# A change to a kernel

A Trainium2 kernel in Tile. Each change is traced through the code before it is run; then its result is given, and at the end why.

## The inputs

From the reference program:

~~~python
D_MODEL = 2048
BATCH = 1
SEQ = 512
DEPTH = 2
N_A_LAYERS = DEPTH // 2
N_B_LAYERS = DEPTH - N_A_LAYERS
SSM_WIDTH = D_MODEL // 2
SSM_GROUP = 16
SSM_GROUPS = SSM_WIDTH // SSM_GROUP
SSM_STATE = 64
DT_MIN = 0.001
DT_MAX = 0.1
N_HEADS = 16
HEAD_DIM = 128
N_KV_HEADS = 4
HEADS_PER_KV = N_HEADS // N_KV_HEADS
ATTN_WIDTH = N_HEADS * HEAD_DIM
KV_WIDTH = N_KV_HEADS * HEAD_DIM
N_BRANCH = 3
CMP_BLOCK = 32
CMP_STRIDE = 16
SEL_BLOCK = 64
N_SELECT = 16
WINDOW = 512
Q_BLOCK = 64
B_IN_WIDTH = ATTN_WIDTH * (1 + N_BRANCH) + N_BRANCH * N_HEADS
LN_EPS = 1e-5
DEEPNORM_ALPHA = (2 * DEPTH) ** 0.25
DEEPNORM_BETA = (8 * DEPTH) ** -0.25
MASK_VALUE = -1e30
FORCE_SCORE = 1e6
kernel_name = "yoco_s5_nsa_deepnorm_trunk"
~~~

The reference program's inputs, by name, type and shape:

~~~text
x: float32 [1, 512, 2048]
a_w_in: float32 [1, 2048, 2048]
a_lam_re: float32 [1, 64, 64]
a_lam_im: float32 [1, 64, 64]
a_log_dt: float32 [1, 64]
a_b_re: float32 [1, 64, 64, 16]
a_b_im: float32 [1, 64, 64, 16]
a_c_re: float32 [1, 64, 16, 64]
a_c_im: float32 [1, 64, 16, 64]
a_d: float32 [1, 1024]
a_w_glu: float32 [1, 1024, 1024]
a_b_glu: float32 [1, 1024]
a_w_out: float32 [1, 1024, 2048]
kv_w: float32 [2048, 3072]
cmp_pos_k: float32 [32, 128]
cmp_w1_k: float32 [4096, 128]
cmp_w2_k: float32 [128, 128]
cmp_pos_v: float32 [32, 128]
cmp_w1_v: float32 [4096, 128]
cmp_w2_v: float32 [128, 128]
b_w_in: float32 [1, 2048, 8240]
b_w_out: float32 [1, 2048, 2048]
ln_g: float32 [2, 2048]
ln_b: float32 [2, 2048]
~~~

## The kernel

This version passes the check below. Parts that the changes do not touch are left out, as marked.

~~~python
import math
from collections import deque
from contextlib import ExitStack
import numpy as np
import concourse.bass as bass
import concourse.tile as tile
from concourse import mybir
from concourse.masks import make_identity
F32 = mybir.dt.float32
F32R = mybir.dt.float32r
I32 = mybir.dt.int32
AF = mybir.ActivationFunctionType
OP = mybir.AluOpType
AX = mybir.AxisListType
PSUM = bass.MemoryType.PSUM
DRAM = bass.MemoryType.DRAM
T = 512
D = 2048
KD = D // 128
E = 1024
KE = E // 128
G = 64
GP = 8
L = 8
NCH = T // L
NH = 16
NKV = 4
ALPHA = 4.0 ** 0.25
LN_EPS = 1e-5
NEG = -1e30
MAGIC = 12582912.0
class Weights:
    RAW, HL = 3, 3
    def __init__(self, nc, pool, units):
        self.nc, self.pool, self.units = nc, pool, units
        self.extra, self.side, self.whole = {}, {}, set()
        self.pool_units = set()
        self.by_dma = set()
        self.raw, self.hl = {}, {}
        self.nd = self.ns = 0
    def _dma(self):
        i = self.nd
        ap = self.units[i]
        t = self.pool.tile([128, 1024], F32, tag="wr", name="wr", bufs=self.RAW)
        n = ap.shape[1]
        self.nc.sync.dma_start(t[:, :n], ap)
        self.raw[i] = t
        self.nd += 1
    def _split(self):
# ... lines 50 to 52 left out
        if i in self.side:
            pool, k = self.side[i]
            t = pool.tile([128, k, 2 * (n // k)], F32R, name="wside")
# ... lines 56 to 62 left out
        pool, tag, bufs = self.extra.get(i, (self.pool, "", self.HL))
        hl = pool.tile([128, 2, 1024], F32R, tag="hl" + tag, name="hl", bufs=bufs)
# ... lines 65 to 74 left out
    def ahead(self, i, loads=RAW - 1):
        i = min(i, len(self.units) - 1)
        while self.ns <= i:
            while self.nd <= min(self.ns + loads, len(self.units) - 1):
                self._dma()
            self._split()
        while self.nd <= min(self.ns + loads, len(self.units) - 1):
            self._dma()
    def get(self, i, ahead=2, loads=RAW - 1):
        self.ahead(i + ahead, loads)
        return self.hl.pop(i)
class Background:
    def __init__(self, lanes, in_turn=False):
        self.order = (lambda i: i) if in_turn else (lambda i: self.ready[i])
        self.lanes = [deque() for _ in range(lanes)]
        self.ready = [0] * lanes
        self.now = 0
    def add(self, lane, gen):
        self.lanes[lane].append(gen)
    def advance(self, lane):
        q, ended = self.lanes[lane], False
        while q:
            try:
                gap = next(q[0])
            except StopIteration:
                q.popleft()
                ended = True
                continue
            if gap is False:
                return ended
            self.ready[lane] = self.now + (GAP if gap is None else gap)
            return True
        return ended
    def step(self):
        for lane in sorted(range(len(self.lanes)), key=self.order):
            if self.advance(lane):
                return True
        return False
    def tick(self, n=3, most=1):
        self.now += n
        for lane in sorted(range(len(self.lanes)), key=self.order):
            if self.ready[lane] <= self.now and self.advance(lane):
                most -= 1
                if not most:
                    return
    def drain(self):
        while self.step():
            pass
        assert not any(self.lanes)
GAP = 18
REST = 21
GS = (12, 24, 24, 24, 24, 21, 24)
GC = (18, 18, 18)
GV = (24, 24, 24, 24, 24, 24)
LANES = (0, 2, 3, 1)
TICK = (3, 1)
def emit(tc, A, out):
    nc = tc.nc
    V, S, P, PE, SP = nc.vector, nc.scalar, nc.gpsimd, nc.tensor, nc.sync
    units, index = [], {}
    def add_units(name, ap, lo=0):
        for i in range(ap.shape[0]):
            index[name, i] = len(units)
            units.append(ap[i])
# ... lines 139 to 160 left out
    with ExitStack() as top:
        const = top.enter_context(tc.tile_pool(name="const", reuse_waits="tile", bufs=1))
        wp = top.enter_context(tc.tile_pool(name="wp", reuse_waits="tile", bufs=1))
        xp = top.enter_context(tc.tile_pool(name="xp", reuse_waits="tile", bufs=1))
        dram = top.enter_context(tc.tile_pool(name="dram", bufs=1, space=DRAM))
        W = Weights(nc, wp, units)
# ... lines 167 to 169 left out
        sz_d = dram.tile([KE, 128, T], F32, name="sz_d")
        x1_d = dram.tile([4, 128, D], F32, name="x1_d")
        y_d = dram.tile([NH, 128, T], F32, name="y_d")
# ... lines 173 to 179 left out
        with ExitStack() as sc:
            y.pool = sc.enter_context(tc.tile_pool(name="yr", reuse_waits="tile", bufs=5, side="right"))
            project_out(c, sc, index["b_w_out"], OUT1, NH, y.h, y.l, y.prep, x1_d, A["ln_g"][1], A["ln_b"][1], out, False)
class Core:
    def __init__(self, tc, A, W, index, const, xp):
        self.tc, self.nc, self.A, self.W, self.index, self.xp = tc, tc.nc, A, W, index, xp
        self.ident = const.tile([128, 128], F32, name="ident")
        make_identity(self.nc, self.ident)
    def mm3(self, o, sh, sl, mh, ml, start, stop):
        PE = self.nc.tensor
        PE.matmul(o, sh, mh, start=start, stop=False)
        PE.matmul(o, sh, ml, start=False, stop=False)
        PE.matmul(o, sl, mh, start=False, stop=stop)
    def split(self, src, h, l):
        self.nc.scalar.copy(h, src)
        self.nc.vector.tensor_tensor(l, src, h.bitcast(F32), OP.subtract)
def horner(V, out, x, c):
    V.tensor_scalar(out, x, c[-1], None, OP.mult)
    for k in range(len(c) - 2, -1, -1):
        V.scalar_tensor_tensor(out, out, c[k], x, OP.add, OP.mult)
# ... lines 200 to 250 left out
def paced(gen, gap):
    for _ in gen:
        yield gap
PAD = 16 * (L - 1)
class S5:
    def __init__(self, c, sc, gT, bg):
        tc = c.tc
        self.bg, self.U = bg, {}
        self.u_d = c.dram.tile([8, GP, 16, L, NCH], F32, name="u_d")
        self.y_d = c.dram.tile([8, L, 16, GP, NCH], F32, name="ys_d")
        self.c, self.tc, self.nc, self.A, self.ident, self.gT = c, tc, tc.nc, c.A, c.ident, gT
        self.p1 = sc.enter_context(tc.tile_pool(name="s5p", reuse_waits="tile", bufs=1, side="right"))
        self.tb = sc.enter_context(tc.tile_pool(name="s5t", reuse_waits="tile", bufs=1, side="right"))
        self.ps = sc.enter_context(tc.tile_pool(name="s5ps", reuse_waits="tile", bufs=1, space=PSUM, side="right"))
# ... lines 265 to 268 left out
        self.k_d = c.dram.tile([8, GP, 16, PAD + 128], F32, name="k_d")
        zero = self.tb.tile([64, PAD], F32, tag="ta", name="zero")
# ... lines 271 to 273 left out
    def load(self, ct):
        if ct >= 8 or ct in self.raw:
            return
        raw = self.tb.tile([128, 4, GP, 16], F32, tag="raw", name="raw", bufs=2)
        self.nc.gpsimd.dma_start(raw, self.A["bc"][ct])
        dk = self.tb.tile([16, GP, 16], F32, tag="dk", name="dk", bufs=2)
        self.nc.gpsimd.dma_start(dk, self.A["d"][ct].partition_broadcast(16))
        self.raw[ct] = raw, dk
    def params(self):
        nc, A, p1 = self.nc, self.A, self.p1
        V, S, P, SP = nc.vector, nc.scalar, nc.gpsimd, nc.sync
        scratch = self.tb.tile([128, 18, G], F32, tag="W1", name="scratch", bufs=2)
        pw = self.tb.tile([128, 17 * G], F32, tag="tb", name="pw")
        slot = iter(range(18))
        def new(nm):
            return scratch[:, next(slot)]
# ... lines 290 to 294 left out
        sg = p1.tile([128, 1], F32, name="sg")
# ... lines 296 to 309 left out
        self.load(0)
        self.bg.add(2, self.turns(cs, sn, e, ld, dt, x, th, new("tf"), new("tg")))
        yield
        X = pw[:, 512:].rearrange("p (g n) -> p g n", n=9)
        Y = p1.tile([128, G, 9], F32, name="Y")
        Xs = p1.tile([128, G, 9], F32, name="Xs")
# ... lines 316 to 328 left out
        cr = p1.tile([128, G], F32, name="cr")
        sci = p1.tile([128, G], F32, name="sci")
# ... lines 331 to 361 left out
        m8 = p1.tile([128, G], F32, name="m8")
# ... lines 363 to 367 left out
    def turns(self, cs, sn, c, u0, u1, u2, u3, d, e):
        P, p1 = self.nc.gpsimd, self.p1
        RB = p1.tile([128, 2, G, 8], F32, name="RB")
        RA = p1.tile([128, 2, G, 4], F32, name="RA")
# ... lines 372 to 398 left out
        t = self.tb.tile([128, 2, G, 8], F32, tag="rt1", name="rtmp")
        def turn(Co, So, C, Sn, cn, sn_, t):
            P.tensor_tensor(t[:, 0], Sn, sn_, OP.mult)
            P.tensor_tensor(t[:, 1], C, sn_, OP.mult)
            P.tensor_tensor(Co, C, cn, OP.mult)
            P.tensor_tensor(Co, Co, t[:, 0], OP.subtract)
            P.tensor_tensor(So, Sn, cn, OP.mult)
            P.tensor_tensor(So, So, t[:, 1], OP.add)
# ... lines 407 to 416 left out
        self.nsb = p1.tile([128, G, 8], F32, name="nsb")
        P.tensor_scalar(self.nsb, RB[:, 1], -1.0, None, OP.mult)
        self.turned = True
        yield 1
    def rotation(self, ct):
        V, S, tb = self.nc.vector, self.nc.scalar, self.tb
        gs = slice(ct * GP, ct * GP + GP)
        M = NCH // 2
        CS = tb.tile([128, 2, GP, NCH], F32, tag="CS", name="CS")
        t = tb.tile([128, 2, GP, M], F32, tag="rt1", name="rt1")
        sh = [128, GP, 4, 8]
        ca, sa = (self.RA[:, i, gs].unsqueeze(3).to_broadcast(sh) for i in range(2))
        cb, sb, nsb = (z[:, gs].unsqueeze(2).to_broadcast(sh) for z in (self.RB[:, 0], self.RB[:, 1], self.nsb))
        late = CS[:, :, :, M:]
        for o, p, q in ((late[:, 0], ca, cb), (late[:, 1], sa, cb), (t[:, 0], sa, nsb), (t[:, 1], ca, sb)):
            V.tensor_tensor(o.rearrange("p g (a b) -> p g a b", a=4), p, q, OP.mult)
        V.tensor_tensor(late, late, t, OP.add)
        yield
        for i in range(2):
            S.mul(CS[:, i, :, :M], late[:, i, :, ::-1], (1.0, -1.0)[i])
        self.rot[ct] = CS[:, 0], CS[:, 1]
        yield
    def tables(self, ct):
        nc, tb = self.nc, self.tb
        V, S, P, PE, SP = nc.vector, nc.scalar, nc.gpsimd, nc.tensor, nc.sync
        gs = slice(ct * GP, ct * GP + GP)
        t = {}
        def new(nm, shape, bufs=1, tag=None):
            t[nm] = tb.tile([128] + shape, F32, tag=tag or nm, name=nm, bufs=bufs)
            return t[nm]
        self.load(ct)
        raw, dk = self.raw.pop(ct)
        R1, R2, D1, D2 = (raw[:, i] for i in range(4))
        sh = [128, GP, 16]
        cr = self.cr[:, gs].unsqueeze(2).to_broadcast(sh)
        sci = self.sci[:, gs].unsqueeze(2).to_broadcast(sh)
        B1, B2 = new("B1", [GP, 16]), new("B2", [GP, 16])
        ta, tb_ = new("ta", [GP, 9, 16]), new("tb", [GP, 9, 16])
        u, v = ta[:, :, 0], tb_[:, :, 0]
        V.tensor_tensor(u, R1, cr, OP.mult)
        V.tensor_tensor(v, R2, sci, OP.mult)
        V.tensor_tensor(B1, u, v, OP.add)
        V.tensor_tensor(u, R2, cr, OP.mult)
        V.tensor_tensor(v, R1, sci, OP.mult)
        V.tensor_tensor(B2, u, v, OP.subtract)
        B1s, B2s = new("B1s", [GP, 16]), new("B2s", [GP, 16])
        S.activation(B1s, B1, AF.Copy, scale=self.sg)
        S.activation(B2s, B2, AF.Copy, scale=self.sg)
        kd = tb.tile([16, GP, 16], F32, tag="kd", name="kd")
        V.tensor_tensor(kd, dk, self.ident[0:16, 0:16].unsqueeze(1).to_broadcast([16, GP, 16]), OP.mult)
        yield
        s9 = [128, GP, 9, 16]
        W1 = new("W1", [GP, 9, 16], 2)
        V.tensor_tensor(ta, self.Xs[:, gs].unsqueeze(3).to_broadcast(s9), D1.unsqueeze(2).to_broadcast(s9), OP.mult)
        yield
        V.tensor_tensor(tb_, self.Y[:, gs].unsqueeze(3).to_broadcast(s9), D2.unsqueeze(2).to_broadcast(s9), OP.mult)
        self.load(ct + 1)
        yield
        V.tensor_tensor(W1, ta, tb_, OP.subtract)
        yield
        Q, qb = (z[:, :, 0:8].rearrange("p g k c -> p g (k c)").rearrange("p g (c s) -> p g c s", s=L)
                 for z in (ta, tb_))
        s8 = [128, GP, 16, 8]
        V.tensor_tensor(Q, self.Xs[:, gs, 0:8].unsqueeze(2).to_broadcast(s8), B1s.unsqueeze(3).to_broadcast(s8), OP.mult)
        yield
        V.tensor_tensor(qb, self.Y[:, gs, 0:8].unsqueeze(2).to_broadcast(s8), B2s.unsqueeze(3).to_broadcast(s8), OP.mult)
        yield
        kp = tb.tile([16, GP, L, 16], F32, tag="kp", name="kp")
        kps = self.ps.tile([16, GP * 128], F32, tag="y", name="kps")
        for g in range(GP):
            PE.matmul(kps[:, g * 128:g * 128 + 128], B1[:, g], W1[:, g, 0:8], start=True, stop=True)
            if g == 3:
                yield
        S.copy(kp, kps.rearrange("p (g j c) -> p g j c", g=GP, j=L))
        yield
        V.tensor_tensor(Q, Q, qb, OP.subtract)
        yield
        V.tensor_tensor(kp[:, :, 0], kp[:, :, 0], kd, OP.add)
        SP.dma_start(self.k_d[ct, :, :, PAD:].rearrange("g c n -> c g n"), kp.rearrange("p g j c -> p g (j c)"))
        yield
        Tz = new("Tz", [GP, L, 16], 2)
        n = PAD + 128
        for g in range(GP):
            band = self.k_d[ct, g, 0, 0:128].unsqueeze(0)
            SP.dma_start(Tz[:, g].rearrange("p t c -> p (t c)"),
                         bass.AP(band.tensor, band.offset, [[n, 16], [16, L], [1, 128]]))
        Bst = new("Bst", [GP, 128])
        for half in range(2):
            qps = self.ps.tile([128, 4, 128], F32, tag="tp", name="qps", bufs=2)
            for g in range(4):
                PE.transpose(qps[:, g], Q[:, half * 4 + g].rearrange("p c s -> p (c s)"), self.ident)
            S.copy(Bst[:, half * 4:half * 4 + 4], qps)
        self.tab[ct] = t
        yield
    def bring(self, ct):
        SP = self.nc.sync
        yield 12
        while self.summed < ct - 2:
            yield False
        U = self.tb.tile([128, GP, NCH], F32, tag="U", name="U", bufs=2)
        SP.dma_start(U, self.u_d[ct].rearrange("g c s k -> (c s) g k"))
        self.U[ct] = U
        yield 2
    def land(self, ct):
        yield 12
        self.nc.sync.dma_start(self.gT[:, ct].rearrange("p (s k) -> p s k", s=L),
                                self.y_d[ct].rearrange("s c g k -> (c g) s k"))
        yield 12
        self.done = ct
        yield 2
    def apply(self, ct):
        nc, tb = self.nc, self.tb
        V, S, P, PE, SP = nc.vector, nc.scalar, nc.gpsimd, nc.tensor, nc.sync
        U, t = self.U.pop(ct), self.tab.pop(ct)
        C, Sn = self.rot.pop(ct)
        def turn(o, x, y, op):
            for i in (0, 64):
                V.tensor_tensor(o[i:i + 64], x[i:i + 64], y[64 - i:128 - i], op)
        s1 = self.ps.tile([128, GP, NCH], F32, tag="s1", name="s1", bufs=2)
        for g in range(GP):
            PE.matmul(s1[:, g], t["Bst"][:, g], U[:, g], start=True, stop=True)
            if g == 3:
                yield
        e1 = tb.tile([128, GP, NCH], F32, tag="e1", name="e1")
        e2 = tb.tile([128, GP, NCH], F32, tag="e2", name="e2")
        H = tb.tile([128, GP, NCH], F32, tag="H", name="H")
        M8 = tb.tile([128, GP, NCH], F32, tag="M8", name="M8")
        V.memset(M8[:, :, 0:1], 0.0)
        S.copy(M8[:, :, 1:], self.m8[:, ct * GP:ct * GP + GP].unsqueeze(2).to_broadcast([128, GP, NCH - 1]))
        yield
        V.tensor_tensor(e1, s1, C, OP.mult)
        V.tensor_tensor(e2, s1, Sn, OP.mult)
        turn(e1, e1, e2, OP.subtract)
        def fl(z):
            return z.rearrange("p g k -> p (g k)")
        V.tensor_tensor_scan(fl(H), fl(M8), fl(e1), 0.0, OP.mult, OP.add)
        yield
        n = NCH - 1
        V.memset(e1[:, :, 0:1], 0.0)
        V.tensor_tensor(e1[:, :, 1:], H[:, :, :n], C[:, :, :n], OP.mult)
        V.tensor_tensor(e2[:, :, 1:], H[:, :, :n], Sn[:, :, :n], OP.mult)
        turn(e1[:, :, 1:], e1[:, :, 1:], e2[:, :, 1:], OP.add)
        yield
        ys = self.ps.tile([128, GP, NCH], F32, tag="s1", name="yps", bufs=2)
        for g in range(GP):
            PE.matmul(ys[:, g], t["Tz"][:, g].rearrange("p t c -> p (t c)"), U[:, g], start=True, stop=False)
            PE.matmul(ys[:, g], t["W1"][:, g, 1:9].rearrange("p t c -> p (t c)"), e1[:, g], start=False, stop=True)
            if g % 2 and g < 7:
                yield
        self.summed = ct
        gy = tb.tile([128, GP, NCH], F32, tag="H", name="gy")
        S.activation(gy, ys, AF.Gelu_apprx_tanh)
        S.dma_start(self.y_d[ct].rearrange("s c g k -> (s c) g k"), gy)
        self.bg.add(2, self.land(ct))
        yield
    def chain(self):
        yield from paced(self.params(), PACE)
        t, p, r = self.tables(0), self.tables(1), self.rotation(0)
        for what in START:
            if what == "r":
                while not self.turned:
                    yield False
                next(r)
            elif what == "b":
                while not self.banks:
                    yield False
            elif what in "tp":
                next({"t": t, "p": p}[what])
            yield SLOT
        for ct in range(8):
            while ct not in self.U:
                yield False
            a = self.apply(ct)
            r = self.rotation(ct + 1) if ct < 7 else iter(())
            t = p
            p = self.tables(ct + 2) if ct < 6 else iter(())
            for step in CYCLE.split():
                for what in step:
                    next({"a": a, "t": t, "p": p, "r": r}[what], None)
                yield SLOT
XL_DVE = (0, 1, 10, 11, 12, 13, 14, 15)
TPACE = 2
PACE = 9
DMA_FROM = 9
EARLY = 2
ESPLIT = -4
UA = 1
SLOT = 3
START = 'ttttttb....ttttt.rprppp'
CYCLE = 'a a t a t a tt rt t ar t a a p a p ap p'
L0_TILES = [('u', 4), ('z', 0), ('u', 5), ('z', 1), ('u', 6), ('z', 2), ('z', 3), ('u', 7), ('z', 4), ('z', 5), ('z', 6), ('z', 7)]
def layer0_in(c, sc, sz_d):
    tc, nc, A, W, index, mm3, split = c.tc, c.nc, c.A, c.W, c.index, c.mm3, c.split
    V, S, P, PE, SP = nc.vector, nc.scalar, nc.gpsimd, nc.tensor, nc.sync
    xh = c.xp.tile([128, KD, T], F32R, tag="xh", name="xh")
    xl = c.xp.tile([128, KD, T], F32R, tag="xl", name="xl")
    left = ExitStack()
    g_p = left.enter_context(tc.tile_pool(name="gp", reuse_waits="tile", bufs=1))
    gT = g_p.tile([128, KE, T], F32, name="gT")
    pj = left.enter_context(tc.tile_pool(name="pj", reuse_waits="tile", bufs=2, space=PSUM))
    right = ExitStack()
    st = right.enter_context(tc.tile_pool(name="st", reuse_waits="tile", bufs=1, side="right"))
    bg = Background(3)
    s5 = S5(c, right, gT, bg)
    def z_out(n, ps):
        z = st.tile([128, T], F32, tag="z", name="z", bufs=2)
        S.activation(z, ps, AF.Tanh, scale=0.5)
        V.scalar_tensor_tensor(z, z, 1.0, ps, OP.add, OP.mult)
        SP.dma_start(sz_d[n], z)
    def u_out(n, ps):
        S.copy(gT[:, n].rearrange("p (s k) -> p s k", s=L), ps.rearrange("p (k s) -> p s k", s=L)[:, ::-1])
    def u_back(n):
        S.dma_start(s5.u_d[n].rearrange("g c s k -> (g c) (s k)"), gT[:, n])
        bg.add(1, s5.bring(n))
    def by_time(a):
        return a.rearrange("p (s k) -> p k s", s=L)
    def split_g(k):
        split(by_time(gT[:, k]), *(z.rearrange("p (k s) -> p k s", s=L) for z in gs[k]))
    spare = ("z", "z", "U", "U", "e1", "e2", "H")
    xr = {}
    def load_x(k):
        if k < KD:
            i = k % len(spare)
            pool = st if i < 2 else s5.tb
            xr[k] = pool.tile([128, T], F32, tag=spare[i], name="xr", bufs=spare.count(spare[i]))
            SP.dma_start(xr[k], A["xT"][k])
    bg.add(0, s5.chain())
    pss = [pj.tile([128, T], F32, tag="ps", name="ps") for _ in range(2)]
    pss += [s5.ps.tile([128, T], F32, tag="tp", name="ps", bufs=2) for _ in range(2)]
    load_x(0)
    W.ahead(0, 0)
    for k in (1, 2):
        load_x(k)
    for u, ks in enumerate([(0,), (1,)] + [(k, k + 1) for k in range(2, KD, 2)]):
        h, l = W.get(u, 0, 1)
        for k in ks:
            load_x(k + 3)
            x = xr.pop(k)
            S.copy(xh[:, k], x)
            (V if k in XL_DVE else P).tensor_tensor(xl[:, k], x, xh[:, k].bitcast(F32), OP.subtract)
            if k == ks[-1]:
                W.ahead(u + 1)
            for n in range(4):
                lo = 512 * (k - ks[0]) + 128 * n
                ns = slice(lo, lo + 128)
                mm3(pss[n], h[:, ns], l[:, ns], xh[:, k], xl[:, k], k == 0, k == KD - 1)
                bg.tick()
    for n in range(4):
        u_out(n, pss[n])
        if n == UA:
            W.ahead(10)
    for n in range(4):
        u_back(n)
    s5.banks = True
    gs = [tuple(g_p.tile([128, T], F32R, tag=f"g{k}{z}", name="g") for z in "hl") for k in range(EARLY)]
    for what in L0_TILES:
        if what == L0_TILES[ESPLIT]:
            for k in range(EARLY):
                split_g(k)
        ps = pj.tile([128, T], F32, tag="ps", name="ps")
        for u in range(2):
            h, l = W.get(index[what] + u, 1)
            for k in range(8):
                if k == 2:
                    W.ahead(index[what] + u + 2)
                kk = 8 * u + k
                ks = slice(k * 128, k * 128 + 128)
                mm3(ps, h[:, ks], l[:, ks], xh[:, kk], xl[:, kk], kk == 0, kk == 15)
                bg.tick(3, 2)
        n = what[1]
        if what[0] == "u":
            u_out(n, ps)
            u_back(n)
        else:
            z_out(n, ps)
    gh = c.xp.tile([128, KE, T], F32R, tag="xh", name="gh")
    gl = c.xp.tile([128, KE, T], F32R, tag="xl", name="gl")
    gs += [(gh[:, k], gl[:, k]) for k in range(EARLY, KE)]
    pss, hls = [], []
    for n in range(2):
        pss.append(pj.tile([128, T], F32, tag="ps", name="ps"))
        hls.append(W.get(index["w_glu", n], 1))
    for k in range(KE):
        while s5.done < k:
            bg.step()
        if k >= EARLY:
            split_g(k)
        for n in range(2):
            h, l = hls[n]
            ks = slice(k * 128, k * 128 + 128)
            mm3(pss[n], h[:, ks], l[:, ks], *gs[k], k == 0, k == KE - 1)
        bg.tick(6)
    bg.drain()
    right.close()
    c.first = c.scope.enter_context(tc.tile_pool(name="first", reuse_waits="tile", bufs=1, side="right")).tile([128, 2, T], F32, name="first")
    yscope = ExitStack()
    y_p = yscope.enter_context(tc.tile_pool(name="yp", reuse_waits="tile", bufs=1, side="right"))
    yh = y_p.tile([128, KE, T], F32R, name="yh")
    yl = y_p.tile([128, KE, T], F32R, name="yl")
    gt = left.enter_context(tc.tile_pool(name="gst", reuse_waits="tile", bufs=2))
    bias = gt.tile([128, KE], F32, name="bias", bufs=1)
    SP.dma_start(bias, A["b_glu"])
    S.activation(bias, bias, AF.Copy, scale=0.5)
    zs = {}
    def load_z(n):
        if n < KE:
            zs[n] = gt.tile([128, T], F32, tag="z", name="z", bufs=3)
            SP.dma_start(zs[n], sz_d[n])
    load_z(0)
    load_z(1)
    for n in range(KE):
        load_z(n + 2)
        if n < 2:
            ps = pss[n]
        else:
            h, l = W.get(index["w_glu", n])
            ps = pj.tile([128, T], F32, tag="ps", name="ps")
            for k in range(KE):
                ks = slice(k * 128, k * 128 + 128)
                mm3(ps, h[:, ks], l[:, ks], *gs[k], k == 0, k == KE - 1)
        z = zs.pop(n)
        zk = z.rearrange("p (k s) -> p k s", s=L)
        V.scalar_tensor_tensor(zk, zk, 0.25, by_time(gT[:, n]), OP.mult, OP.mult)
        sig = gt.tile([128, T], F32, tag="sig", name="sig")
        S.activation(sig, ps, AF.Tanh, scale=0.5, bias=bias[:, n:n + 1])
        V.scalar_tensor_tensor(sig, sig, 1.0, z, OP.add, OP.mult)
        split(sig, yh[:, n], yl[:, n])
    left.close()
    return yh, yl, yscope
OUT0 = [(cc, (0, 1, 2, 3)) for cc in range(4)]
OUT1 = [(cc, (0, 1, 2, 3)) for cc in range(4)]
def project_out(c, sc, u0, steps, K, yh, yl, prep, x_res, ln_g, ln_b, x_out, turn):
    tc, nc, W, mm3, split, ident = c.tc, c.nc, c.W, c.mm3, c.split, c.ident
    V, S, P, PE, SP = nc.vector, nc.scalar, nc.gpsimd, nc.tensor, nc.sync
    st = sc.enter_context(tc.tile_pool(name="ost", reuse_waits="tile", bufs=1))
    pj = sc.enter_context(tc.tile_pool(name="opj", reuse_waits="tile", bufs=6, space=PSUM))
    pt = sc.enter_context(tc.tile_pool(name="opt", reuse_waits="tile", bufs=2, space=PSUM))
    n_u = K // 2
    u1 = u0 + len(steps) * n_u
    for i in range(2):
        W.extra[u1 - 4 + i] = (st, "x", 2)
        if turn:
            W.extra[u1 + 1 + i] = (st, "x", 2)
    gb = st.tile([128, D], F32, name="gb")
    bb = st.tile([128, D], F32, name="bb")
    P.dma_start(gb, ln_g.partition_broadcast(128))
    P.dma_start(bb, ln_b.partition_broadcast(128))
    v = st.tile([128, 4, D], F32, name="v")
    stats = st.tile([128, 4, 4, 6], F32, name="stats")
    mv = st.tile([128, 4, 2], F32, name="mv")
    rs = st.tile([128, 4, 3], F32, name="rs")
    eps = st.tile([128, 1], F32, name="eps")
    P.memset(eps, LN_EPS)
    if turn:
        W.pool_units.update(u1 + i for i in OPOOL)
    res = {}
    xq = [(cc, t) for cc, ts in steps for t in ts]
    def load_res():
        if xq:
            cc, t = xq.pop(0)
            xr = st.tile([128, 512], F32, tag="xr", name="xr", bufs=3)
            SP.dma_start(xr, x_res[t, :, cc * 512:cc * 512 + 512])
            res[cc, t] = xr
    for _ in range(3):
        load_res()
    def add(cc, t, ps):
        cs = slice(cc * 512, cc * 512 + 512)
        V.scalar_tensor_tensor(v[:, t, cs], res.pop((cc, t)), ALPHA, ps, OP.mult, OP.add)
        V.bn_stats(stats[:, t, cc], v[:, t, cs])
        load_res()
    if turn:
        xh = c.xp.tile([128, KD, T], F32R, tag="xh", name="x1h")
        xl = c.xp.tile([128, KD, T], F32R, tag="xl", name="x1l")
    turned = [0] * 4
    fg = FG[turn]
    def finish(t):
        V.bn_aggr(mv[:, t], stats[:, t])
        r, q, nb = (rs[:, t, i:i + 1] for i in range(3))
        S.activation(r, mv[:, t, 1:2], AF.Sqrt, bias=eps)
        vs, gs, bs = ([z[:, cc * 512:cc * 512 + 512] for cc in range(4)] for z in (v[:, t], gb, bb))
        how = LN_HOW[turn][t]
        late = []
        early = [cc for cc in range(4) if how[cc] != "p"]
        for i, cc in enumerate(early):
            V.scalar_tensor_tensor(vs[cc], vs[cc], mv[:, t, 0:1], gs[cc], OP.subtract, OP.mult)
            if i % 2:
                yield fg[0]
            if i == (len(early) - 1 if turn else 1):
                V.reciprocal(r, r)
                V.tensor_scalar(q, mv[:, t, 1:2], LN_EPS, r, OP.add, OP.mult)
                V.tensor_scalar(q, q, r, -0.5, OP.mult, OP.mult)
                V.tensor_scalar(r, q, 1.5, r, OP.add, OP.mult)
                if "p" in how:
                    V.tensor_scalar(nb, mv[:, t, 0:1], r, -1.0, OP.mult, OP.mult)
        for cc in sorted(range(4), key=lambda cc: "pmd".index(how[cc])):
            if how[cc] == "d":
                V.scalar_tensor_tensor(vs[cc], vs[cc], r, bs[cc], OP.mult, OP.add)
            elif how[cc] == "m":
                S.activation(vs[cc], vs[cc], AF.Copy, scale=r)
                P.tensor_tensor(vs[cc], vs[cc], bs[cc], OP.add)
            else:
                S.activation(vs[cc], vs[cc], AF.Identity, scale=r, bias=nb)
                P.tensor_tensor(vs[cc], vs[cc], gs[cc], OP.mult)
                P.tensor_tensor(vs[cc], vs[cc], bs[cc], OP.add)
            if not turn:
                o = x_out[t, :, cc * 512:cc * 512 + 512]
                if how[cc] == "d":
                    SP.dma_start(o, vs[cc])
                elif POUT:
                    P.dma_start(o, vs[cc])
                else:
                    late.append((o, vs[cc]))
            yield fg[1]
        if not turn:
            for o, z in late:
                SP.dma_start(o, z)
            return
        SP.dma_start(x_out[t], v[:, t])
        yield fg[2]
        ts = slice(t * 128, t * 128 + 128)
        for cc in range(4):
            tp = pt.tile([128, 4, 128], F32, name="tp")
            for i in range(4):
                PE.transpose(tp[:, i], vs[cc][:, i * 128:i * 128 + 128], ident)
            h, l = (z[:, 4 * cc:4 * cc + 4, ts] for z in (xh, xl))
            S.copy(h, tp)
            yield fg[3]
            V.tensor_tensor(l, tp, h.bitcast(F32), OP.subtract)
            turned[t] += 1
    bg = Background(4, True)
    def done(cc, t, ps):
        add(cc, t, ps)
        if cc == 3:
            bg.add(t, finish(t))
            bg.advance(t)
    for step, (cc, tiles) in enumerate(steps):
        us = u0 + step * n_u
        ps = {t: pj.tile([128, 512], F32, tag="ps", name="ps") for t in tiles}
        def part(u, t, h, l):
            for k2 in range(2):
                k = 2 * u + k2
                ks = slice(k2 * 512, k2 * 512 + 512)
                ts = slice(t * 128, t * 128 + 128)
                mm3(ps[t], yh[:, k, ts], yl[:, k, ts], h[:, ks], l[:, ks], k == 0, k == K - 1)
                bg.tick(3, 2)
        last = 4 if step == len(steps) - 1 else 0
        for u in range(n_u - last):
            if step == 0 and u == 2:
                S.activation(rs[:, 0, 0:1], eps, AF.Sqrt)
            if step == 0:
                for k in range(2 * u + 2 if u else 0, min(2 * u + 4, K)):
                    prep(k)
            h, l = W.get(us + u)
            for t in tiles:
                part(u, t, h, l)
        if last:
            hl = [W.get(u1 - 4 + i, 3 - i) for i in range(4)]
        for t in tiles:
            for i in range(last):
                part(n_u - 4 + i, t, *hl[i])
                if t == 3 and turn:
                    W.ahead(u1 + i)
            done(cc, t, ps[t])
    if not turn:
        bg.drain()
        return
    ps = [pj.tile([128, T], F32, tag="ps", name="ps") for _ in range(2)]
    hl = [W.get(u1 + i, 3 - i) for i in range(4)]
    for half in range(2):
        ts = slice(256 * half, 256 * half + 256)
        while min(turned[2 * half:2 * half + 2]) < 4:
            bg.step()
        for n in range(2):
            for kk in range(KD):
                h, l = hl[2 * n + kk // 8]
                ks = slice(kk % 8 * 128, kk % 8 * 128 + 128)
                mm3(ps[n][:, ts], h[:, ks], l[:, ks], xh[:, kk, ts], xl[:, kk, ts], kk == 0, kk == KD - 1)
                bg.tick(1.5)
    bg.drain()
    for n in range(2):
        S.copy(c.first[:, n], ps[n])
    return xh, xl
POUT = 0
FG = {True: (9, 1, 9, 6), False: (4, 3)}
LN_HOW = {True: ('pddp', 'dppd', 'mdmm', 'dmmm'), False: ('ppdd', 'ppdd', 'ppdd', 'pddd')}
OPOOL = (0, 1, 2, 3)
TWO = 11
YOUT = 1
def layer1_sequence():
    def kv(c, g):
        return ("kv", c, g)
# ... lines 908 to 922 left out
OFF = {3: 0, 2: 512, 1: 896}
SCORES = (
# ... lines 925 to 932 left out
class Attention:
    def __init__(self, c, sc, y_d):
# ... lines 935 to 937 left out
        self.st = sc.enter_context(tc.tile_pool(name="ast", reuse_waits="tile", bufs=1, side="right"))
        self.pp = sc.enter_context(tc.tile_pool(name="aps", reuse_waits="tile", bufs=1, space=PSUM, side="right"))
        nc, st = tc.nc, self.st
        V, P = nc.vector, nc.gpsimd
        self.causal = st.tile([128, 128], F32, name="causal")
# ... lines 943 to 945 left out
        self.cadd = st.tile([128, 4, 32], F32, name="cadd")
        self.cval = st.tile([128, 4, 32], F32, name="cval")
# ... lines 948 to 951 left out
        self.gate = st.tile([128, 4, 48], F32, name="gate")
# ... lines 953 to 959 left out
    def gates(self, gt):
        yield
        gps = self.pp.tile([128, 4, 96], F32, tag="pt", name="gps", bufs=2)
        for t in range(4):
            self.nc.tensor.transpose(gps[:, t], gt[:, t * 128:t * 128 + 128], self.ident[0:96, 0:96])
        self.nc.vector.tensor_copy(self.gate, gps[:, :, 0:48])
        self.nc.vector.tensor_tensor(self.gate, self.gate, gps[:, :, 48:96], OP.add)
        self.nc.scalar.activation(self.gate, self.gate, AF.Tanh, scale=0.5)
        self.nc.vector.tensor_scalar(self.gate, self.gate, 1.0, 0.25, OP.add, OP.mult)
        yield
    def need(self, cond):
        while not cond():
            yield False
    def kc_tiles(self, c, pool):
        V, S, P, SP = self.nc.vector, self.nc.scalar, self.nc.gpsimd, self.nc.sync
        self.cp = pool
        kh = pool.tile([128, 16, 130], F32R, tag=f"kch{c}", name="kch")
        kl = pool.tile([128, 16, 130], F32R, tag=f"kcl{c}", name="kcl")
        pos = pool.tile([128, 32], F32, tag=f"pos{c}", name="pos")
# ... lines 979 to 981 left out
        w2 = pool.tile([128, 128], F32, tag=f"w2{c}", name="w2")
        P.dma_start(w2, self.A["cmp_w2"][c])
        w2h = pool.tile([128, 128], F32R, tag=f"w2h{c}", name="w2h")
        w2l = pool.tile([128, 128], F32R, tag=f"w2l{c}", name="w2l")
# ... lines 986 to 988 left out
    def ready(self, what):
        if what[0] == "q":
            return what[1] < 3 or self.scored >= what[1] - 3
        if what[0] == "z":
            return what[2] < 2 or (what[1], what[2] - 2) not in self.z
        return what[1] < 2 or what[2] < 2 or self.past_v.get(what[2] - 2, 0) == 8
    def kc_in(self, c, g, ps):
        kh, kl = self.kc[c]
        self.split(ps.rearrange("p (m r) -> p r m", r=16),
                   *(z[:, :, 1:129].rearrange("p r (m g) -> p r m g", g=NKV)[:, :, :, g] for z in (kh, kl)))
    def compress(self, c, i, W, u):
        PE = self.nc.tensor
        kh, kl = self.kc[c]
        if i == 0:
            self.cps[c] = self.pp.tile([128, 2, 2, 128], F32, tag=f"o{c}", name="cps")
# ... lines 1004 to 1015 left out
    def compress_end(self, c):
        V, S, P, PE = self.nc.vector, self.nc.scalar, self.nc.gpsimd, self.nc.tensor
        st, cp, mm3, split = self.st, self.cp, self.mm3, self.split
        o = self.cps.pop(c)
        a = cp.tile([126, 2, 128], F32, tag="ca", name="ca")
# ... lines 1021 to 1023 left out
        ap = self.pp.tile([128, 2, 126], F32, tag="pt", name="cap", bufs=2)
        for half in range(2):
            PE.transpose(ap[:, half], a[:, half], self.ident[0:126, 0:126])
        at = cp.tile([128, 126], F32, tag="cat", name="cat")
        b = cp.tile([128, 1], F32, tag="cb", name="cb")
        t = cp.tile([128, NKV, 32], F32, tag="ct", name="ct")
# ... lines 1030 to 1035 left out
        th = cp.tile([128, NKV, 3, 32], F32R, tag="cth", name="cth")
        tl = cp.tile([128, NKV, 3, 32], F32R, tag="ctl", name="ctl")
# ... lines 1038 to 1042 left out
        p2 = self.pp.tile([128, 4, 128], F32, tag="pt", name="p2", bufs=2)
        if c == 0:
            mm3(p2[:, 0], w2h, w2l, th[:, :, 0], tl[:, :, 0], True, True)
            kc = st.tile([128, NKV, 2, 32], F32R, name="kcmp")
# ... lines 1047 to 1050 left out
        else:
# ... lines 1052 to 1054 left out
            vc = st.tile([96, NKV, 128], F32R, name="vcmp")
# ... lines 1056 to 1059 left out
    def kcmp_in(self, g):
        if self.kcmp is not None:
            for z in range(2):
                self.nc.gpsimd.tensor_copy(self.keys[g][z][:, T:T + 32], self.kcmp[:, g, z])
    def kv_in(self, c, g, ps):
        st, S = self.st, self.nc.scalar
        if c % 2 == 0:
            if g not in self.keys:
                self.keys[g] = [st.tile([128, 2 * T + 32], F32R, tag=f"keys{z}", name="keys", bufs=2) for z in "hl"]
# ... lines 1069 to 1076 left out
        vt = st.tile([128, T], F32, tag="vt", name="vt", bufs=2)
        S.copy(vt, ps)
        def turn():
            yield
            tp = self.pp.tile([128, 4, 128], F32, tag="pt", name="tp", bufs=2)
            for i in range(4):
                self.nc.tensor.transpose(tp[:, i], vt[:, i * 128:i * 128 + 128], self.ident)
            vh = st.tile([128, 4, 128], F32R, tag=f"vh{c}", name="vh", bufs=2)
            vl = st.tile([128, 4, 128], F32R, tag=f"vl{c}", name="vl", bufs=2)
            self.split(tp, vh, vl)
            self.kv[c, g] = (vh, vl)
            yield
        return turn()
    def q_in(self, h, ps):
        st = self.wk
        qh = st.tile([128, T], F32R, tag="qh", name="qh", bufs=3)
        ql = st.tile([128, T], F32R, tag="ql", name="ql", bufs=3)
        self.nc.scalar.activation(qh, ps, AF.Copy, scale=SCALE)
        self.nc.vector.scalar_tensor_tensor(ql, ps, SCALE, qh.bitcast(F32), OP.mult, OP.subtract)
        self.q[h] = (qh, ql)
    def z_in(self, b, h, ps):
        z = self.wk.tile([128, T], F32, tag=f"z{b}", name="z", bufs=2)
        self.nc.scalar.activation(z, ps, AF.Tanh, scale=0.5)
        self.nc.vector.scalar_tensor_tensor(z, z, 1.0, ps, OP.add, OP.mult)
        self.z[b, h] = z
    def add(self, b, h, o):
        V, P = self.nc.vector, self.nc.gpsimd
        z = self.z.pop((b, h))
        if h not in self.y:
            y = self.wk.tile([128, T], F32, tag="y", name="y", bufs=2)
            self.y[h] = [y, 1]
            V.tensor_tensor(y, o, z, OP.mult)
            return
        y = self.y[h]
        V.tensor_tensor(z, o, z, OP.mult)
        P.tensor_tensor(y[0], y[0], z, OP.add)
        y[1] += 1
        if y[1] == 3:
            (P if YOUT else self.nc.sync).dma_start(self.y_d[h], y[0])
    def room(self, b, h):
        return (b, h) in self.z and self.turn(h)
    def turn(self, h):
        return h < 2 or self.y[h - 2][1] == 3
    def scores(self, h):
        V, S = self.nc.vector, self.nc.scalar
# ... lines 1122 to 1127 left out
        pc = st.tile([128, 4, 32], F32, tag="pc", name="pc", bufs=2)
        m = st.tile([128, 2, 4], F32, tag="m", name="m", bufs=2)
        for gap, (b, blocks, last) in zip(GS, SCORES):
            yield from self.need(lambda: all(self.past_p[i] >= h - len(b) for i in b))
            for i in b:
                if len(b) > 1:
                    if i == 1:
                        first = st.tile([128, 2, 128], F32, tag="p0", name="p0", bufs=2)
                    self.p[h, i] = {0: first[:, i - 1]}
                    self.sums[h, i] = st.tile([128, 4], F32, tag=f"r{i}", name="r", bufs=2)
                elif 1 not in self.p[h, i]:
                    p = st.tile([128, 1152], F32, tag=f"p{i}", name="p")
                    self.p[h, i].update({j: p[:, OFF[j]:OFF[j] + 128 * (j + 1)] for j in (1, 2, 3)})
            s = pp.tile([128, 512], F32, tag="s", name="s", bufs=2)
# ... lines 1142 to 1167 left out
    def exp(self, h, b, i, s, m):
        self.nc.vector.tensor_reduce(m[:, b - 1, i:i + 1], s, AX.X, OP.max, negate=True)
        self.nc.scalar.activation(self.p[h, b][i], s, AF.Exp, bias=m[:, b - 1, i:i + 1],
                                  accum_out=self.sums[h, b][:, i:i + 1])
    def cmp(self, h):
        V, S, P, PE, SP = self.nc.vector, self.nc.scalar, self.nc.gpsimd, self.nc.tensor, self.nc.sync
# ... lines 1174 to 1177 left out
        p3 = st.tile([128, 4, 3, 32], F32, tag="p3", name="p3")
        m = st.tile([128, 4], F32, tag="mc", name="mc")
        r = st.tile([128, 4], F32, tag="rc", name="rc")
# ... lines 1181 to 1194 left out
        tp = pp.tile([128, 512], F32, tag="pt", name="tp", bufs=2)
        for i in range(4):
            PE.transpose(tp[0:96, 128 * i:128 * i + 128], p3[:, i].rearrange("p z n -> p (z n)"), ident)
        ph = st.tile([96, 512], F32R, name="pch")
# ... lines 1199 to 1202 left out
        slot = self.outs.pop()
        o = pp.tile([128, T], F32, tag=f"o{slot}", name="o")
# ... lines 1205 to 1208 left out
    def full(self, h, b):
        V, S, P, PE, SP = self.nc.vector, self.nc.scalar, self.nc.gpsimd, self.nc.tensor, self.nc.sync
# ... lines 1211 to 1223 left out
        for j in range(5):
            if j < 4:
                n = 128 * (4 - j)
                tp = pp.tile([128, 512], F32, tag="pt", name="tp", bufs=2)
# ... lines 1228 to 1230 left out
                ph = st.tile([128, 512], F32R, tag=f"ph{b}", name="ph", bufs=2)
                pl = st.tile([128, 512], F32R, tag=f"pl{b}", name="pl", bufs=2)
# ... lines 1233 to 1236 left out
            if j > 0:
                if o is None:
                    yield from self.need(lambda: self.outs and self.turn(h))
                    slot = self.outs.pop()
                    o = pp.tile([128, T], F32, tag=f"o{slot}", name="o")
# ... lines 1242 to 1249 left out
SCALE = 128.0 ** -0.5
def layer1_in(c, sc, seq, xh, xl, y_d):
    tc, nc, A, W, index, mm3, split = c.tc, c.nc, c.A, c.W, c.index, c.mm3, c.split
    V, S, P, PE, SP = nc.vector, nc.scalar, nc.gpsimd, nc.tensor, nc.sync
    pj = sc.enter_context(tc.tile_pool(name="pj1", reuse_waits="tile", bufs=2, space=PSUM))
    at = Attention(c, sc, y_d)
    W.ahead(index[seq[2]] + 1)
    bg = Background(4)
    cscope = ExitStack()
    cp = cscope.enter_context(tc.tile_pool(name="cmpp", reuse_waits="tile", bufs=1))
# ... lines 1260 to 1264 left out
    for what in seq[2:]:
        u0 = index[what]
        if what[0] == "gate":
            w = W.get(u0)
            ps = pj.tile([128, T], F32, tag="ps", name="ps")
# ... lines 1270 to 1275 left out
            gt = cp.tile([96, T], F32, name="gt")
            S.copy(gt, ps[0:96])
            bg.add(2, at.gates(gt))
            continue
        if what[0] == "cmp":
            at.compress(what[1], what[2], W, u0)
            if what[2] == 3:
                bg.add(1 + what[1], at.compress_end(what[1]))
            continue
        if what == seq[-1]:
            y = Heads(c, y_d, at.wk)
        ps = pj.tile([128, T], F32, tag="ps", name="ps")
        for u in range(2):
            h, l = W.get(u0 + u)
            for k in range(8):
                kk = 8 * u + k
                ks = slice(k * 128, k * 128 + 128)
                mm3(ps, h[:, ks], l[:, ks], xh[:, kk], xl[:, kk], kk == 0, kk == 15)
                bg.tick(*TICK)
        if what == ("q", 0):
            bg.drain()
            cscope.close()
            at.wk = sc.enter_context(tc.tile_pool(name="awk", reuse_waits="tile", bufs=1))
        if what == seq[-1]:
            y.begin()
        while not at.ready(what):
            assert bg.step(), what
        if what[0] == "kv" and what[1] < 2:
            if what[2] == 0:
                at.kc_tiles(what[1], cp)
            at.kc_in(what[1], what[2], ps)
        elif what[0] == "kv":
            t = at.kv_in(what[1], what[2], ps)
            if t is not None:
                bg.add(0, t)
        elif what[0] == "q":
            at.q_in(what[1], ps)
            for lane, gen in zip(LANES, (at.cmp(what[1]), at.scores(what[1]), at.full(what[1], 1),
                                         at.full(what[1], 2))):
                bg.add(lane, gen)
        else:
            at.z_in(what[1], what[2], ps)
    bg.drain()
    return y
class Heads:
    def __init__(self, c, y_d, first):
        self.c, self.y_d, self.first, self.yr, self.pool = c, y_d, first, {}, None
        for k in range(4):
            self.load(k)
    def load(self, k):
        if k < NH:
            self.yr[k] = self.first.tile([128, T], F32, tag=("qh", "ql")[k % 2], name="yr", bufs=3) if k < 4 else \
                self.pool.tile([128, T], F32, tag="yr", name="yr")
            self.c.nc.sync.dma_start(self.yr[k], self.y_d[k])
    def begin(self):
        self.h = self.c.xp.tile([128, NH, T], F32R, tag="xh", name="y1h")
        self.l = self.c.xp.tile([128, NH, T], F32R, tag="xl", name="y1l")
        for k in range(2):
            self.split(k)
    def split(self, k):
        self.c.split(self.yr.pop(k), self.h[:, k], self.l[:, k])
    def prep(self, k):
        self.load(k + 4)
        if k >= 2:
            self.split(k)
def tiles_by_column(w):
    K, N = w.shape
    return np.ascontiguousarray(
        w.reshape(K // 1024, 8, 128, N // 128, 128).transpose(3, 0, 2, 1, 4)).reshape(-1, 128, 1024)
def tiles_by_row(w):
    K, N = w.shape
    return np.ascontiguousarray(
        w.reshape(K // 256, 2, 128, N // 512, 512).transpose(3, 0, 2, 1, 4)).reshape(-1, 128, 1024)
def layout(x, a_w_in, a_lam_re, a_lam_im, a_log_dt, a_b_re, a_b_im, a_c_re, a_c_im, a_d, a_w_glu, a_b_glu, a_w_out,
           kv_w, cmp_pos_k, cmp_w1_k, cmp_w2_k, cmp_pos_v, cmp_w1_v, cmp_w2_v, b_w_in, b_w_out, ln_g, ln_b):
    def both(p, q):
        return np.concatenate([p, q], 0)
# ... lines 1353 to 1381 left out
def build(nc, arrays):
    A = {n: nc.dram_tensor(n, a.shape, mybir.dt.from_np(a.dtype), kind="ExternalInput").ap()
         for n, a in arrays.items()}
    out = nc.dram_tensor("out", (4, 128, D), F32, kind="ExternalOutput").ap()
    with tile.TileContext(nc) as tc:
        with tc.manual_schedule():
            emit(tc, A, out)
def kernel(**inputs):
    import concourse.bacc as bacc
    from concourse.bass_utils import run_bass_kernel_spmd
    arrays = {n: np.ascontiguousarray(a) for n, a in
              layout(**{n: np.asarray(a) for n, a in inputs.items()}).items()}
    nc = bacc.Bacc("TRN2", target_bir_lowering=False, num_devices=1)
    build(nc, arrays)
    r = run_bass_kernel_spmd(nc, [arrays], core_ids=[0])
    return r.results[0]["out"].reshape(1, T, D)
~~~

## The check

Each version is built for the chip and then run in the instruction-level simulator with its race detector on. The run must end, and the outputs must be finite and agree with the reference within bounds. A version can fail by a data race, a semaphore race, a deadlock, NaN or inf, wrong values, a read of memory that it has not written, or a refusal by the build. The simulator fills memory that was never written with NaN and refuses most reads of bytes that still belong to an earlier tile. Tile gives a tile its slot at its first write; tiles of one tag take their slots in the order in which the code first writes them, while other ready work may be reordered; a deadlock over slots is found when the kernel is built.

## Change 1, to the kernel above

~~~diff
--- before.py
+++ after.py
@@ -621,8 +621,10 @@
     def z_out(n, ps):
         z = st.tile([128, T], F32, tag="z", name="z", bufs=2)
         S.activation(z, ps, AF.Tanh, scale=0.5)
+        yield 9
         V.scalar_tensor_tensor(z, z, 1.0, ps, OP.add, OP.mult)
         SP.dma_start(sz_d[n], z)
+        yield 1
     def u_out(n, ps):
         S.copy(gT[:, n].rearrange("p (s k) -> p s k", s=L), ps.rearrange("p (k s) -> p s k", s=L)[:, ::-1])
     def u_back(n):
@@ -688,7 +690,8 @@
             u_out(n, ps)
             u_back(n)
         else:
-            z_out(n, ps)
+            bg.add(1, z_out(n, ps))
+            bg.advance(1)
     gh = c.xp.tile([128, KE, T], F32R, tag="xh", name="gh")
     gl = c.xp.tile([128, KE, T], F32R, tag="xl", name="gl")
     gs += [(gh[:, k], gl[:, k]) for k in range(EARLY, KE)]
~~~

### Trace

1. Hunks.
 - Hunk 1 turns `z_out` into a generator. Its Tanh reads `ps` and writes `z` (pool `st`, tag "z", bufs=2). After `yield 9`, the vector op reads `z` and `ps`, then the DMA writes `sz_d[n]`.
 - Hunk 2 replaces the direct call by `bg.add(1, z_out(n, ps))` and `bg.advance(1)`. It touches background lane 1 and the lifetime of `ps` (pool `pj`, tag "ps", bufs=2, PSUM).

2. Operands. Engines, operands and shapes are as before: Tanh and `scalar_tensor_tensor` each take one PSUM tensor, and the DMA goes from SBUF to DRAM. There is no space change. Legality closes here.

3. Does `bg.advance(1)` start this `z_out`? `advance` runs `next(q[0])`, the head of the lane's deque. Lane 1 is also fed by `u_back`: `bg.add(1, s5.bring(n))`. Before `L0_TILES`, u_back(0..3) puts bring(0..3) on it. The first entry `('u', 4)` appends bring(4), and only then does `('z', 0)` append z_out(0). So z_out(0) stands behind any bring still unfinished, and the call advances that one instead.

4. When does bring(4) end? It holds at `while self.summed < ct - 2: yield False`, which needs summed >= 2. On `False`, `advance` returns with the generator still at the head, so nothing behind it moves. `summed` is set by `self.summed = ct` in `apply`. Its initial value is not printed; bring(0) must get past `summed < -2` before apply(0) can start, which fits a start of -1.

5. Chain speed. `chain` stops at "b" in START until `s5.banks = True`, set just before the `L0_TILES` loop. Each `tick(3, 2)` adds 3 to `now` and gives a lane at most one advance; a chain slot yields SLOT=3, so the chain makes at most one slot per tick. One tile has 2*8 = 16 ticks.
 After "b" START has `....ttttt.rprppp`: 16 slots. CYCLE has 18 steps. In `apply` the yields come at g==3, after M8, after the scan, after e1, and at g=1, 3, 5; the eighth `next` sets `summed`. The letters "a" stand in steps 1, 2, 4, 6, 10, 12, 13, 15, 17, so the eighth is step 15.

6. Counting from the loop's start: summed=0 no earlier than about tick 16+15 = 31, summed=1 about 49, summed=2 about 67. Waits on `turned` or `U` only delay this. `bg.advance(1)` touches lane 1 only, so it does not speed lane 0.

7. Tiles: u4 takes ticks 1-16, z0 17-32, u5 33-48, z1 49-64. z_out(0) is queued after tick 32, and its Tanh is not issued before about tick 67.

8. Which slot does z1 need? With bufs=2, u5 takes u4's slot, already read by `u_out`; z1 takes z0's. z1's first `mm3` write is at tick 49, while z0's two reads of that slot come around tick 67 and later. The matmul must wait for z0's release, which includes the Tanh and the vector op after `yield 9`.

9. Could those reads simply run ahead, since z0's matmuls are done? On ScalarE they stand behind instructions issued between ticks 49 and 67, such as `S.copy(kp, kps...)`, `S.copy(Bst...)` and the Gelu of `ys`. Those need PE work issued in the same span (`kps`, `qps`, `ys`), which stands behind z1's blocked matmul on PE. z1's own reads stand later still on lane 1. `build` uses `tc.manual_schedule()`, so the code's order is the order given. The Trainium skill's PSUM page says the ScalarE and VectorE queues are strict FIFO and that TensorE matmuls start and complete in program order. The cycle is PE waits for z0's slot, ScalarE's Tanh waits behind a copy, and the copy waits for PE.
 Only a builder that hoists the Tanh and vector op over about a tile of code would escape it.

10. Remaining places. Could Python spin instead? z_out has no `yield False`, and bring waits only on chain progress, so `bg.drain()` can empty the lanes. Its position before `right.close()` and before `load_z` means every `sz_d` write precedes its reads in code, and `st` is still open. The "z" slots of `load_x` were read long before. These close. Later z tiles repeat the hazard: z1 stands behind bring(5), which needs summed=3.

11. Weighing. No data is read stale, because the slot rule holds the new writer back. The same rule makes the failure: z1's accumulator needs a bank whose last readers are issued later, behind work dependent on PE. This follows from tick counts that are lower bounds, so it is expected on every schedule in code order. The forecast is a deadlock over the `pj` slots, found at build.

Verdict before the run: it deadlocks (chance of passing: 6 in 100).

### Result

The version deadlocked.

~~~text
DeadlockException: Deadlock detected!
Tile ps_1277 (needed by I-1278, InstMatmult from kernel.py::190) is waiting for a slot of tag 'ps' (without tag= or offset=, a tile's tag is its name) of pool 'pj' (bufs=2); all of that tag's slots are held by ps_1114, ps_800.
If the tiles on a line above must be live at the same time, raise bufs= for their tag or give some of them another tag.
  line 1398, in kernel: build(nc, arrays)
  line 1389, in build: with tile.TileContext(nc) as tc:
~~~

## Trying a fix

Steps 3 to 9 found it: z_out(0) is queued behind bring(4) on lane 1. The waiting ps_1277 is likely z1's accumulator, needing the slot of ps_800, likely z0's; ps_1114 is likely u5's. z_out needs its own lane, emptied before the w_glu accumulators reuse pj.

~~~diff
--- before.py
+++ after.py
@@ -617,5 +617,5 @@
     right = ExitStack()
     st = right.enter_context(tc.tile_pool(name="st", reuse_waits="tile", bufs=1, side="right"))
-    bg = Background(3)
+    bg = Background(4)
     s5 = S5(c, right, gT, bg)
     def z_out(n, ps):
@@ -691,6 +691,8 @@
             u_back(n)
         else:
-            bg.add(1, z_out(n, ps))
-            bg.advance(1)
+            bg.add(3, z_out(n, ps))
+            bg.advance(3)
+    while bg.advance(3):
+        pass
     gh = c.xp.tile([128, KE, T], F32R, tag="xh", name="gh")
     gl = c.xp.tile([128, KE, T], F32R, tag="xl", name="gl")
~~~

On lane 3 the Tanh is issued at once and the vector op about three ticks later, well inside the next tile's 16 ticks. The added loop issues z7's vector op before pss[1] takes that slot, and leaves lane 3 empty because z_out never yields False. The new lane may delay chain by a few ticks; the unguarded early split_g needs land(1) before z4, at tick 128, which leaves apparent slack. Passing is likely. Chance of passing: 90 in 100.

The patched version passed the check.

The run confirms that lane 3 frees z_out from `bring`; the patched version was not run on a chip. The patch cures the fault. Its closing loop gives up z7's deferral. "likely z1's accumulator" is false: u5's slot is free after `u_out`, so the id gaps make ps_1114 likely z1's and ps_1277 u6's. The early `split_g` still lacks a `done` guard.

## Why change 1 failed

The message gives the rule: a `pj` tile waits until one of two slots is free. Slots go by what is free. u5's is free once `u_out` has read it, so z1 takes it while z0 keeps the other; z1 itself is queued behind `bring(5)`. The first tile with no slot is u6, whose first matmul comes at tick 65.

z0's Tanh and vector read come only after the `apply(2)` call that sets `summed` to 2, no earlier than tick 67. In that call the Gelu of `ys` needs matmuls issued behind u6's blocked one on PE, and the Tanh stands behind that Gelu on ScalarE. So PE waits for z0's reads, and these wait for PE.

Before the change `z_out` read `ps` in a direct call after the tile's last matmul, so each slot's readers were issued before the next tile began.

On a chip. The build stops while the instructions are being ordered, so no program exists and nothing reaches a chip.

The trace in hindsight. The forecast was right, and the cause found. Steps 3 to 6 decided it, and the recount of CYCLE (18 steps, eighth "a" at step 15) and of START (16 slots after "b") holds.

Step 8, "z1 takes z0's", is false, and with it step 9's "z1's blocked matmul" and step 11's "z1's accumulator needs a bank": the tile that blocks is u6, at tick 65. The cycle still stands there, since 67 is past 65. Step 9's span from tick 49 falls too: the span that counts starts at u6's first matmul, and the instruction sure to lie in it is the Gelu of `ys`, not a copy. The result settles step 9's doubt about a builder that hoists the reads: it did not escape.

To carry over. When the reads that release a PSUM tile move into a background generator, check what already stands in that lane's queue, and count whether those reads are issued before the tag's slots run out, taking any free slot into account. Reads issued later than that deadlock only if they stand behind work that needs the blocked writer.
